# Separate SBUF layouts for the split activations of the first FFN, the mixer and the second FFN, with the hidden tiles and small tensors moved

A Trainium2 kernel in raw Bass, reviewed for correctness before it was run.

## The reference

~~~python
import math
import jax, jax.numpy as jnp
from jax import lax
import numpy as np
D_MODEL = 2048
BATCH = 1
SEQ = 256
DEPTH = 1
N_META = 16
D_FF = 5632
EPS = 1e-6
HG_HEADS = 12
HG_DK = 128
HG_DV = 128
HG_K = HG_HEADS * HG_DK
HG_WIDTH = HG_HEADS * HG_DV
HG_CHUNK = 64
S5_GROUP = 16
S5_GROUPS = 32
S5_WIDTH = S5_GROUP * S5_GROUPS
S5_STATE = 64
DT_MIN = 1e-3
DT_MAX = 1e-1
IN_COLS = 3 * HG_K + HG_WIDTH + S5_WIDTH + 2 * D_MODEL
kernel_name = "hybrid_hgrn2_s5_macaron_meta"
def _rms_norm(x, g):
    xf = x.astype(jnp.float32)
    y = xf * lax.rsqrt(jnp.mean(xf * xf, axis=-1, keepdims=True) + EPS)
    return (y * g.astype(jnp.float32)).astype(x.dtype)
def _swiglu(x, w_gate, w_up, w_down):
    return (jax.nn.silu(x @ w_gate) * (x @ w_up)) @ w_down
def _split_points():
    sizes = (HG_K, HG_K, HG_WIDTH, HG_WIDTH, S5_WIDTH, D_MODEL)
    return [int(v) for v in np.cumsum(sizes)]
def _hgrn2_chunkwise(q, logf, k, v):
    B, L, H, DK = q.shape
    DV = v.shape[-1]
    n = L // HG_CHUNK
    def to_chunks(a):
        return a.reshape(B, n, HG_CHUNK, H, a.shape[-1]).swapaxes(0, 1)
    causal = jnp.tril(jnp.ones((HG_CHUNK, HG_CHUNK), bool))[None, :, :, None, None]
    def step(S, inp):
        qi, gi, ki, vi = inp
        b = jnp.cumsum(gi, axis=1)
        b_last = b[:, -1]
        o_inter = jnp.einsum('bthk,bhkv->bthv', qi * jnp.exp(b), S)
        diff = b[:, :, None] - b[:, None, :]
        decay = jnp.exp(jnp.where(causal, diff, -jnp.inf))
        attn = jnp.einsum('bthk,bshk,btshk->btsh', qi, ki, decay)
        o_intra = jnp.einsum('btsh,bshv->bthv', attn, vi)
        k_dec = ki * jnp.exp(b_last[:, None] - b)
        S_new = jnp.exp(b_last)[..., None] * S + jnp.einsum('bchk,bchv->bhkv', k_dec, vi)
        return S_new, o_inter + o_intra
    S0 = jnp.zeros((B, H, DK, DV), jnp.float32)
    _, o = lax.scan(step, S0, tuple(map(to_chunks, (q, logf, k, v))))
    return o.swapaxes(0, 1).reshape(B, L, H, DV)
def _s5_scan(u, lam_re, lam_im, log_step, b_re, b_im, c_re, c_im, d_skip):
    f32 = jnp.float32
    lr, li = lam_re.astype(f32), lam_im.astype(f32)
    dt = jnp.exp(log_step.astype(f32))[:, None]
    mag = jnp.exp(lr * dt)
    abar_re, abar_im = mag * jnp.cos(li * dt), mag * jnp.sin(li * dt)
    num_re, num_im = abar_re - 1.0, abar_im
    den = lr * lr + li * li
    coef_re = (num_re * lr + num_im * li) / den
    coef_im = (num_im * lr - num_re * li) / den
    br, bi = b_re.astype(f32), b_im.astype(f32)
    bbar_re = coef_re[..., None] * br - coef_im[..., None] * bi
    bbar_im = coef_re[..., None] * bi + coef_im[..., None] * br
    bu_re = jnp.einsum('blgp,gnp->blgn', u, bbar_re)
    bu_im = jnp.einsum('blgp,gnp->blgn', u, bbar_im)
    a_re = jnp.broadcast_to(abar_re, bu_re.shape)
    a_im = jnp.broadcast_to(abar_im, bu_im.shape)
    def combine(e1, e2):
        ar1, ai1, br1, bi1 = e1
        ar2, ai2, br2, bi2 = e2
        return (ar2 * ar1 - ai2 * ai1,
                ar2 * ai1 + ai2 * ar1,
                ar2 * br1 - ai2 * bi1 + br2,
                ar2 * bi1 + ai2 * br1 + bi2)
    _, _, xr, xi = lax.associative_scan(combine, (a_re, a_im, bu_re, bu_im), axis=1)
    y = (jnp.einsum('gpn,blgn->blgp', c_re.astype(f32), xr)
         - jnp.einsum('gpn,blgn->blgp', c_im.astype(f32), xi))
    return y + d_skip.astype(f32) * u
def _mixer(u, lb, w_in, hg_norm, hg_w_proj, s5_lam_re, s5_lam_im, s5_log_step,
           s5_b_re, s5_b_im, s5_c_re, s5_c_im, s5_d, s5_w_glu_a, s5_w_glu_b, w_out):
    f32 = jnp.float32
    B, L, _ = u.shape
    proj = u @ w_in
    q, f_logit, i_in, g_out, s5_u, gate_hg, gate_s5 = jnp.split(proj, _split_points(), axis=-1)
    qh = (jax.nn.silu(q.astype(f32)) * HG_DK ** -0.5).reshape(B, L, HG_HEADS, HG_DK)
    f = lb + (1.0 - lb) * jax.nn.sigmoid(f_logit.astype(f32))
    logf = jnp.log(f).reshape(B, L, HG_HEADS, HG_DK)
    kh = (1.0 - f).reshape(B, L, HG_HEADS, HG_DK)
    vh = i_in.astype(f32).reshape(B, L, HG_HEADS, HG_DV)
    pad = HG_CHUNK - N_META
    padw = ((0, 0), (pad, 0), (0, 0), (0, 0))
    o = _hgrn2_chunkwise(jnp.pad(qh, padw), jnp.pad(logf, padw),
                         jnp.pad(kh, padw), jnp.pad(vh, padw))[:, pad:]
    o = o * lax.rsqrt(jnp.mean(o * o, axis=-1, keepdims=True) + EPS)
    o = o.reshape(B, L, HG_WIDTH) * hg_norm.astype(f32) * jax.nn.silu(g_out.astype(f32))
    y_hg = o.astype(u.dtype) @ hg_w_proj
    us = s5_u.astype(f32).reshape(B, L, S5_GROUPS, S5_GROUP)
    ys = _s5_scan(us, s5_lam_re, s5_lam_im, s5_log_step, s5_b_re, s5_b_im,
                  s5_c_re, s5_c_im, s5_d)
    z = jax.nn.gelu(ys.reshape(B, L, S5_WIDTH)).astype(u.dtype)
    y_s5 = (z @ s5_w_glu_a) * jax.nn.sigmoid(z @ s5_w_glu_b)
    merged = jax.nn.sigmoid(gate_hg) * y_hg + jax.nn.sigmoid(gate_s5) * y_s5
    return merged @ w_out
def setup_inputs(seed: int = 0) -> dict:
    key = jax.random.key(seed)
    ks = jax.random.split(key, 32)
    f32 = jnp.float32
    def nrm(k, shape, scale):
        return jax.random.normal(k, shape, f32) * scale
    def gain(k, shape):
        return 1.0 + 0.02 * jax.random.normal(k, shape, f32)
    Ld = DEPTH
    n_idx = jnp.arange(S5_STATE, dtype=f32)
    return {
        "x": nrm(ks[0], (BATCH, SEQ, D_MODEL), 1.0),
        "meta_tokens": nrm(ks[1], (N_META, D_MODEL), 1.0),
        "norm_ffn1": gain(ks[2], (Ld, D_MODEL)),
        "ffn1_w_gate": nrm(ks[3], (Ld, D_MODEL, D_FF), D_MODEL ** -0.5),
        "ffn1_w_up": nrm(ks[4], (Ld, D_MODEL, D_FF), D_MODEL ** -0.5),
        "ffn1_w_down": nrm(ks[5], (Ld, D_FF, D_MODEL), D_FF ** -0.5),
        "norm_mix": gain(ks[6], (Ld, D_MODEL)),
        "w_in": nrm(ks[7], (Ld, D_MODEL, IN_COLS), D_MODEL ** -0.5),
        "hg_lower_bounds": nrm(ks[8], (Ld + 1, HG_K), 0.1),
        "hg_norm": gain(ks[9], (Ld, HG_WIDTH)),
        "hg_w_proj": nrm(ks[10], (Ld, HG_WIDTH, D_MODEL), HG_WIDTH ** -0.5),
        "s5_lam_re": -0.5 + nrm(ks[11], (Ld, S5_GROUPS, S5_STATE), 0.01),
        "s5_lam_im": math.pi * n_idx + nrm(ks[12], (Ld, S5_GROUPS, S5_STATE), 0.01),
        "s5_log_step": jax.random.uniform(ks[13], (Ld, S5_GROUPS), f32,
                                          math.log(DT_MIN), math.log(DT_MAX)),
        "s5_b_re": nrm(ks[14], (Ld, S5_GROUPS, S5_STATE, S5_GROUP), (2 * S5_GROUP) ** -0.5),
        "s5_b_im": nrm(ks[15], (Ld, S5_GROUPS, S5_STATE, S5_GROUP), (2 * S5_GROUP) ** -0.5),
        "s5_c_re": nrm(ks[16], (Ld, S5_GROUPS, S5_GROUP, S5_STATE), (2 * S5_STATE) ** -0.5),
        "s5_c_im": nrm(ks[17], (Ld, S5_GROUPS, S5_GROUP, S5_STATE), (2 * S5_STATE) ** -0.5),
        "s5_d": nrm(ks[18], (Ld, S5_GROUPS, S5_GROUP), 1.0),
        "s5_w_glu_a": nrm(ks[19], (Ld, S5_WIDTH, D_MODEL), S5_WIDTH ** -0.5),
        "s5_w_glu_b": nrm(ks[20], (Ld, S5_WIDTH, D_MODEL), S5_WIDTH ** -0.5),
        "w_out": nrm(ks[21], (Ld, D_MODEL, D_MODEL), D_MODEL ** -0.5),
        "norm_ffn2": gain(ks[22], (Ld, D_MODEL)),
        "ffn2_w_gate": nrm(ks[23], (Ld, D_MODEL, D_FF), D_MODEL ** -0.5),
        "ffn2_w_up": nrm(ks[24], (Ld, D_MODEL, D_FF), D_MODEL ** -0.5),
        "ffn2_w_down": nrm(ks[25], (Ld, D_FF, D_MODEL), D_FF ** -0.5),
        "norm_final": gain(ks[26], (D_MODEL,)),
    }
def reference(x, meta_tokens, norm_ffn1, ffn1_w_gate, ffn1_w_up, ffn1_w_down, norm_mix,
              w_in, hg_lower_bounds, hg_norm, hg_w_proj, s5_lam_re, s5_lam_im, s5_log_step,
              s5_b_re, s5_b_im, s5_c_re, s5_c_im, s5_d, s5_w_glu_a, s5_w_glu_b, w_out,
              norm_ffn2, ffn2_w_gate, ffn2_w_up, ffn2_w_down, norm_final):
    B = x.shape[0]
    meta = jnp.broadcast_to(meta_tokens.astype(x.dtype)[None], (B, N_META, D_MODEL))
    h = jnp.concatenate([meta, x], axis=1)
    lbs = jnp.cumsum(jax.nn.softmax(hg_lower_bounds.astype(jnp.float32), axis=0), axis=0)
    for l in range(DEPTH):
        h = h + 0.5 * _swiglu(_rms_norm(h, norm_ffn1[l]), ffn1_w_gate[l], ffn1_w_up[l], ffn1_w_down[l])
        mix = _mixer(_rms_norm(h, norm_mix[l]), lbs[l], w_in[l], hg_norm[l], hg_w_proj[l],
                     s5_lam_re[l], s5_lam_im[l], s5_log_step[l], s5_b_re[l], s5_b_im[l],
                     s5_c_re[l], s5_c_im[l], s5_d[l], s5_w_glu_a[l], s5_w_glu_b[l], w_out[l])
        h = h + mix.astype(h.dtype)
        h = h + 0.5 * _swiglu(_rms_norm(h, norm_ffn2[l]), ffn2_w_gate[l], ffn2_w_up[l], ffn2_w_down[l])
    return _rms_norm(h, norm_final)[:, N_META:]
_drawn_inputs = setup_inputs
def setup_inputs(seed=0):
    import zlib
    import numpy as np
    out = dict(_drawn_inputs(seed))
    spreads = {}
    factors = {'meta_tokens': 2.78,
     'norm_ffn1': 6.141,
     'norm_mix': 5.666,
     'hg_lower_bounds': 8.0,
     'hg_norm': 21.989,
     's5_lam_re': 64.0,
     's5_lam_im': 40.184,
     's5_log_step': 41.8,
     's5_b_re': 56.968,
     's5_b_im': 56.792,
     's5_c_re': 56.224,
     's5_c_im': 55.656,
     'norm_ffn2': 23.826,
     'norm_final': 8.408}
    for name, (base, spread) in spreads.items():
        noise = np.random.default_rng([zlib.crc32(name.encode()), seed]).standard_normal(out[name].shape)
        drawn = base * np.exp(spread * noise) if base else spread * noise
        out[name] = __import__('jax').numpy.asarray(drawn.astype(out[name].dtype))
    for name, factor in factors.items():
        out[name] = (out[name] * factor).astype(out[name].dtype)
    return out
~~~

## The kernel before

This version passed the check below.

Parts that the change does not touch are left out, as marked.

~~~python
import concourse.bass as bass
from concourse import mybir
from contextlib import ExitStack
P = 128
D = 2048
DT = D // P
META, SEQ = 16, 256
T = META + SEQ
PITCH = 320
DMA_SCRATCH = 1024
FF = 5632
HEADS, DK = 12, 128
HG = HEADS * DK
GROUPS, GP, STATE = 32, 16, 64
S5W = GROUPS * GP
UT = S5W // P
ST = GROUPS * STATE // P
SPU = ST // UT
EPS = 1e-6
LEVELS = 8
SLOTS = 6
KT, NC = 4, 256
RING = 4
LEAD = 3
FF_BLOCKS = FF // NC
HALVES = (12, 10)
HT = HALVES[0] * 2
HG_BLOCKS = HG // NC
U_BLOCK = 4 * HG_BLOCKS
GATE_BLOCK = U_BLOCK + S5W // NC
GATES = 2 * D // NC
GA = 6
GB = GATES - GA
PAIRED = HEADS - 1
FFN_QUADS = 2 * FF_BLOCKS + 2 * (FF // (KT * P))
Q_U = FFN_QUADS
Q_SCAN = Q_U + S5W // NC
Q_REST = Q_SCAN + ST
Q_HEADS = Q_REST + 3 * HG_BLOCKS - ST
Q_GLU = Q_HEADS + HG_BLOCKS + GATES
Q_PROJ = Q_GLU + 4 * (S5W // (KT * P))
Q_OUT = Q_PROJ + 2 * (HG // (KT * P))
Q_FFN2 = Q_OUT + 2 * (D // (KT * P))
UNITS = 4 * (Q_FFN2 + FFN_QUADS)
PASS_GLU, PASS_PROJ, PASS_OUT, PASS_FFN2 = 4, 8, 10, 12
PASSES_BEFORE = (0, PASS_GLU, PASS_FFN2, 16)
NORM_BANK = (7, 7, 7)
M_HEADS = 20
M_GLU = M_HEADS + HG_BLOCKS + GATES
GLU_BANK = (0, 4, 0, 4) + 3 * (2, 6, 0, 4)
GLU_FREE = {v: 4 * PASS_GLU + (v - 2 if v < 4 else v - 4) + 1 for v in (2, 3, *range(6, 16))}
PROJ_FREE = tuple(4 * PASS_GLU + 12 + GLU_BANK[12:].index(2 * j) + 1 for j in range(4))
PI = 3.14159265358979
TWO_PI_PARTS = (6.28125, 0.0019340515136718750, 1.2556659146e-06)
INV_TWO_PI = 0.15915494309189535
ROUNDER = 12582912.0
GELU_A, GELU_B = 0.044715, 1.5957691216057308
class Tally:
    def __init__(self, engine, sem):
        self.engine, self.sem, self.base, self.n = engine, sem, 0, 0
    def __call__(self, ins):
        ins.then_inc(self.sem, 1)
        self.n += 1
    def join(self):
        self.engine.wait_ge(self.sem, self.base + self.n)
    def turn(self, i, per):
        self.start, self.per = self.n + (self.base if isinstance(self.base, int) else 0), per
        self.base, self.n = i * per + self.start, 0
    def done(self, times):
        assert self.n == self.per, (self.n, self.per)
        self.base, self.n = self.start + times * self.per, 0
def program(nc, hT, gains, ffn1, w_in, hg_lb, hg_norm, w_proj, s5v, s5b, s5c, s5d, w_glu, w_out, ffn2, outT):
    f32, f32r, i32 = mybir.dt.float32, mybir.dt.float32r, mybir.dt.int32
    bf16 = mybir.dt.bfloat16
    ALU, ACT, AX = mybir.AluOpType, mybir.ActivationFunctionType, mybir.AxisListType
    MUL, ADD, SUB = ALU.mult, ALU.add, ALU.subtract
    ds = bass.ds
    top = ExitStack()
    with top:
        def sem(name):
            return top.enter_context(nc.semaphore(name))
        def sb(name, shape, dt=f32):
            return top.enter_context(nc.sbuf_tensor(name, shape, dt))
        raw = sb("raw", [P, RING, KT, NC])
        w_hi = sb("w_hi", [P, RING, KT, NC], f32r)
        lb = sb("lb", [P, 2, HEADS])
        hgn = sb("hgn", [P, HEADS])
        dsk = sb("dsk", [P, UT])
        w_lo = sb("w_lo", [P, RING, KT, NC], f32r)
        h = sb("h", [P, DT, T])
        ss = sb("ss", [P, 2, 2])
        x_home = sb("x_home", [P, DT * 2 * PITCH], f32r)
        xs = x_home[:, :].rearrange("p (k s t) -> p k s t", k=DT, s=2)
        xq = x_home[:, 56:56 + DT * 2 * SEQ].rearrange("p (k s t) -> p k s t", k=DT, s=2)
        gain = sb("gain", [P, 4, DT])
        ones = sb("ones", [P, P])
        ident = sb("ident", [P, P])
        scr = sb("scr", [P, 6, T])
        mag = sb("mag", [P, ST])
        small = sb("small", [P, 4])
        spare = sb("spare", [P, 1])
        ps = top.enter_context(nc.psum_tensor("ps", [P, 8, 512], f32))
        def at(offset, name, shape, dt=f32):
            with ExitStack() as c:
                if offset:
                    c.enter_context(nc.sbuf_tensor("below_" + name, [P, offset], f32))
                return c.enter_context(nc.sbuf_tensor(name, shape, dt))
        HID = 2 * HT * PITCH
        TAB = HID + 2016
        hs = at(0, "hs", [P, HT, 2, PITCH], f32r)
        hq = at(56, "hq", [P, HT, 2, SEQ], f32r)
        def x_side(index, side):
            return xq[:, :, side, :] if index == 2 else xs[:, :, side, 0:T]
        def h_side(f, side):
            return hq[:, :, side, :] if f else hs[:, :, side, 0:T]
        sv = at(HID, "sv", [P, 14, ST])
        lbt = at(HID + 1760, "lbt", [P, 3, HEADS])
        bd = at(HID + 224, "bd", [P, 2, ST, 2 * GP])
        btmp = at(HID + 1248, "btmp", [P, ST * 32])
        bprod = at(HID + 1760, "bprod", [P, ST, GP])
        e_re = at(TAB, "e_re", [P, ST, T])
        e_im = at(TAB + ST * T, "e_im", [P, ST, T])
        bt = at(TAB + 2 * ST * T, "bt", [P, UT, 2, P])
        cd = at(TAB + 2 * ST * T + 1024, "cd", [P, ST, 2, 2 * GP])
        QFV = 3 * HEADS * T
        qfv = at(0, "qfv", [P, 3 * HEADS, T])
        ys = at(QFV, "ys", [P, UT, SEQ])
        U5 = QFV + UT * SEQ
        u5 = at(U5, "u5", [P, UT, T])
        st_u = at(8 * T, "st_u", [P, 2, SEQ], f32r)
        st_b = at(10 * T, "st_b", [P, 2, 2, P], f32r)
        past_meta = at(U5 + UT * T, "past_meta", [P, 2, ST, META])
        st_c = at(U5 + UT * T + T + 256, "st_c", [P, SPU, 2, 2 * GP])
        sx = at(U5 + UT * T + T + 512, "sx", [P, SPU, 2, SEQ])
        inv = at(U5 + UT * T + T + 512 + SPU * 2 * SEQ, "inv", [P, T])
        assert U5 + UT * T + 2 * T + 512 + SPU * 2 * SEQ <= TAB
        gates_a = at(QFV, "gates_a", [P, 2 * GA, SEQ])
        zs = at(QFV + 3072, "zs", [P, UT, 2, SEQ], f32r)
        z_hi, z_lo = zs[:, :, 0, :], zs[:, :, 1, :]
        gout = at(QFV + 5120, "gout", [P, HEADS, SEQ])
        HD = QFV + 5120 + 3072
        qs = at(HD, "qs", [P, LEVELS + 1, SEQ])
        ks = at(HD + 2304, "ks", [P, LEVELS, T])
        fm = at(HD + 2304 + 2176, "fm", [P, 544])
        v_four = at(HD + 5024, "v_four", [P, P])
        mask = at(HD + 6560, "mask", [P, SLOTS, P], bf16)
        dmask = at(HD + 5408, "dmask", [P, SLOTS, 32], bf16)
        prod = at(HD + 5536, "prod", [P, 2, SLOTS, 32])
        dia = at(HD + 5920, "dia", [P, 2, 32])
        sgs = at(HD + 6048, "sgs", [P, 2, SEQ])
        zg = at(U5, "zg", [P, UT, SEQ])
        att = at(HD + 6560, "att", [P, 3, P])
        att_m = at(HD + 6944, "att_m", [P, 2, P])
        v_tok = at(HD + 7200, "v_tok", [P, 2, P])
        v_meta = at(HD + 7456, "v_meta", [P, P])
        inv_seq = at(HD + 7584, "inv_seq", [P, SEQ])
        assert HD + 7584 + SEQ <= TAB + 2 * ST * T + 2048
        o_hi = at(0, "o_hi", [P, HEADS, T], f32r)
# ... lines 159 to 164 left out
        last_four = at(HD + 2 * D, "last_four", [P, 4, SEQ])
        raw_ready = [sem(f"raw_ready{j}") for j in range(RING)]
        hi_ready = sem("hi_ready")
        lo_ready = sem("lo_ready")
# ... lines 169 to 261 left out
        def _(sp):
            def load(j, w, group, col, u):
                if not isinstance(u, int) or u >= RING:
                    sp.wait_ge(lo_ready, u + 1)
                packed, across = w
                sp.dma_start(raw[:, j:j + 1, :, :].rearrange("p a t n -> p a (t n)"),
                             packed[ds(group * across + col, 1), :, :].rearrange("u p x -> p u x")).then_inc(raw_ready[j], 16)
            def column_block(w, col, q, before=None):
                for j in range(4):
                    if before:
                        before(j)
                    load(j, w, j, col, 4 * q + j)
            def passes(w, first_group, groups, q):
                for p in range(2):
# ... lines 276 to 278 left out
                    q += groups
                return q
            def load_x(k0, k1, landed):
                sp.dma_start(h[:, k0:k1, :], hT[:, k0:k1, :]).then_inc(landed, 16)
            def load_first(w_gate, w_up):
                first_unit = w_gate[0][0].rearrange("p (k n) -> p k n", n=NC)
                sp.dma_start(raw[:, 0, 0:1, :], first_unit[:, 0:1, :]).then_inc(w_first, 16)
                load_x(0, 1, x_first)
                load_x(1, KT, x_in[0])
                sp.dma_start(raw[:, 0, 1:KT, :], first_unit[:, 1:KT, :]).then_inc(raw_ready[0], 16)
                for g in range(4):
                    if g:
                        load_x(4 * g, 4 * g + 4, x_in[g])
                        load(2 * g % RING, w_gate, g, 0, 2 * g)
                    load((2 * g + 1) % RING, w_up, g, 0, 2 * g + 1)
            def load_small(j):
                if j == 0:
# ... lines 296 to 308 left out
            def ffn(w_gate, w_up, w_down, q):
                first = 0
                for blocks in HALVES:
                    peeled = 1 if q == 0 else 0
                    if peeled:
                        load_first(w_gate, w_up)
                        column_block(w_gate, 1, 2, load_small)
                        column_block(w_up, 1, 3)
                    with sp.Fori(2 * peeled, blocks) as b:
                        column_block(w_gate, b + first, b * 2 + q)
                        column_block(w_up, b + first, b * 2 + q + 1)
                    q += 2 * blocks
                    q = passes(w_down, first // 2, blocks // 2, q)
                    first += blocks
            def columns(first, n, q):
                with sp.Fori(0, n) as b:
                    column_block(w_in, b + first, b + q)
            ffn(*ffn1, 0)
            columns(U_BLOCK, 2, Q_U)
            with sp.Fori(0, UT) as ut:
                column_block(w_in, ut, ut * SPU + Q_SCAN)
                for jj in range(1, SPU):
                    column_block(w_in, ut * 3 + HG_BLOCKS + jj - 1, ut * SPU + Q_SCAN + jj)
            columns(UT, HG_BLOCKS - UT, Q_REST)
            columns(3 * HG_BLOCKS, HG_BLOCKS, Q_HEADS)
            columns(GATE_BLOCK, GATES, Q_HEADS + HG_BLOCKS)
            for v in range(16):
                load(v % 4, w_glu[v % 2], 0, v // 2, 4 * Q_GLU + v)
            passes(w_proj, 0, HG // (KT * P), Q_PROJ)
            passes(w_out, 0, D // (KT * P), Q_OUT)
            ffn(*ffn2, Q_FFN2)
            out = outT
            for c in range(4):
                sp.wait_ge(y_left, c + 1)
                sp.dma_start(out[0:P, 512 * c:512 * c + 512], y_tok[:, 0, 512 * c:512 * c + 512]).then_inc(stored[c], 16)
            for c in range(4):
                sp.wait_ge(stored[c], 16)
        @block.tensor
        def _(pe):
            pe.sem_inc(unit_done, RING)
            pe.sem_inc(bu_done, 1)
            pe.sem_inc(cx_done, 1)
            def keep_warm(n, bank):
                for _ in range(n):
                    pe.matmul(ps[:, bank, 0:P], ones[:, :], ones[:, :], start=True, stop=True)
            def unit(j, u, banks, n, rhs, start, stop, need=None, wide=False, by_tile=False):
                first = isinstance(u, int) and u < RING
                if not first:
                    pe.wait_ge(lo_ready, u + RING + 1)
                by_column = [(c, k) for c in range(2) for k in range(KT)]
                by_row = [(c, k) for k in range(KT) for c in range(2)]
                for c, k in by_column if need is None else by_row:
                    if need is not None and c == 0:
                        pe.wait_ge(x_ready, need + k + 1)
                    if first and c == 0 and u == 0 and k == 1:
                        keep_warm(5, 7)
                    if first and c == 0 and u == 0 and k < KT - 1:
                        pe.wait_ge(first_lo, k + 1)
                    elif first and c == 0 and u and k == 0:
                        pe.wait_ge(first_lo, KT - 1 + u)
                    elif first and c == 0 and k == (KT // 2 if u else KT - 1):
                        pe.wait_ge(lo_ready, u + RING + 1)
                    out = ps[:, banks + c, 0:n]
                    hi, lo = w_hi[:, j, k, c * P:(c + 1) * P], w_lo[:, j, k, c * P:(c + 1) * P]
                    xh, xl, x = rhs(k)
                    if wide:
                        pe.matmul(ps[:, banks + c, 0:2 * n].rearrange("p (s t) -> p s t", s=2), hi, x,
                                  start=start and k == 0, stop=False)
                    else:
                        pe.matmul(out, hi, xh, start=start and k == 0, stop=False)
                        pe.matmul(out, hi, xl, start=False, stop=False)
                    last = pe.matmul(out, lo, xh, start=False, stop=stop and k == KT - 1)
                    if by_tile and c == 0 and k == KT - 1:
                        last.then_inc(tile_done, 1)
                last.then_inc(unit_done, 1)
            def halves_of(x):
                return x[:, 0, :], x[:, 1, :], x
            def rows(parts, first, c0, n):
                return lambda k: halves_of(parts[:, first + k, :, c0:c0 + n])
            def column_block(q, banks, c0, x_need, between=None, fresh=False, wide=False, parts=xs):
                skipped = 0 if parts is xq else c0
                for j in range(4):
                    by_tile = fresh
                    if not by_tile:
                        pe.wait_ge(x_ready, x_need + 4 * j + 4)
                    unit(j, 4 * q + j, banks, T - c0, rows(parts, 4 * j, skipped, T - c0), j == 0, j == 3,
                         x_need + 4 * j if by_tile else None, wide)
                    if between:
                        between(j)
            def one_pass(index, q, groups, parts, c0, n, need, free=None, wide=False, final=False):
                def quad(g, start, stop):
                    need(g)
                    for j in range(4):
                        if start and free:
                            free(j)
                        if start and index:
                            pe.wait_ge(pair_out, PROJ_FREE[j] if index == PASS_PROJ else 4 * (index - 1) + j + 1)
                        def rhs(k):
                            if parts is None:
                                kk = ds(g * 4 + k, 1)
                                return (o_hi[:, kk, 0:n].rearrange("p a t -> p (a t)"),
                                        o_lo[:, kk, :].rearrange("p a t -> p (a t)"), None)
                            if isinstance(g, int):
                                return halves_of(parts[:, 4 * g + k, :, c0:c0 + n])
                            return halves_of(parts[:, ds(g * 4 + k, 1), :, c0:c0 + n].rearrange("p a s t -> p (a s) t"))
                        unit(j, (g + q) * 4 + j, 2 * j, n, rhs, start, stop,
                             wide=wide and not (final and j == 3), by_tile=final and stop and j == 3)
                quad(0, True, groups == 1)
                if groups > 2:
                    with pe.Fori(1, groups - 1) as g:
                        quad(g, False, False)
                if groups > 1:
                    quad(groups - 1, False, True)
            def norm(index, c0):
                if index:
                    pe.wait_ge(pair_out, 4 * PASSES_BEFORE[index])
                pe.wait_ge(folded, index + 1)
                pe.matmul(ps[:, NORM_BANK[index], 0:T - c0], ones[:, :], scr[:, 4, c0:T], start=True, stop=True)\
                    .then_inc(sq_used, 1)
            def last_norm():
                def sums(k, start, stop):
                    for b in range(2):
                        ins = pe.matmul(ps[:, 2 + b, 511:512], scr[:, k, META + b * P:META + (b + 1) * P], ones[:, 0:1],
                                        start=start, stop=stop)
                    return ins
                pe.wait_ge(pair_out, 4 * PASSES_BEFORE[3] - 2)
                pe.wait_ge(tile_sq, 1)
                sums(2, True, False)
                pe.wait_ge(folded, 4)
                sums(4, False, False)
                pe.wait_ge(sq_ready, 8 * 3 + 8)
                sums(3, False, True).then_inc(sq_used, 1)
                for q4 in range(4):
                    if q4 < 3:
# ... lines 443 to 453 left out
            def ffn(f, c0, q):
                first, index = 0, f * PASS_FFN2
                for blocks in HALVES:
# ... lines 457 to 459 left out
                    def first_blocks():
                        pe.wait_ge(gated, 1)
                        pe.wait_ge(hidden, 1)
                        for u in range(2 * RING):
                            g, s = u // 2, u % 2
                            unit(u % RING, u, 2 * s, T, rows(xs, 4 * g, 0, T), g == 0, g == 3, 4 * g)
                        column_block(2, 4, 0, 0, lambda j: norm(0, 0) if j == 0 else None)
                        pe.wait_ge(hidden, 2)
                        column_block(3, 2, 0, 0)
                    def block(b, mean=False):
                        pe.wait_ge(gated, b + done + 1)
                        column_block(b * 2 + q, 0, c0, f * 2 * DT, fresh=mean, wide=f == 1, parts=(xs, xq)[f])
                        if mean:
                            norm(2 * f, c0)
                        pe.wait_ge(hidden, b + done + 1)
                        column_block(b * 2 + q + 1, 2, c0, f * 2 * DT, wide=f == 1, parts=(xs, xq)[f])
                    peeled = 0 if first else 1
                    if peeled:
# ... lines 478 to 481 left out
                    for p in range(2):
                        def free(j):
                            if j < 2:
                                pe.wait_ge((gated, hidden)[j], 1 + done + blocks)
                        one_pass(index, q, blocks // 2, (hs, hq)[f], 0, T - c0,
                                 lambda g: pe.wait_ge(h_ready, g * 2 + done + 2), None if p else free, f == 1,
                                 bool(f and first and p))
# ... lines 489 to 495 left out
            pe.wait_ge(pair_out, 4 * PASS_GLU - 2)
            column_block(Q_U, 0, 0, DT, lambda j: norm(1, 0) if j == 1 else None, fresh=True)
            pe.wait_ge(bbar_ready, 1)
            for ut in range(UT):
# ... lines 500 to 502 left out
            last.then_inc(bt_psum, 1)
            column_block(Q_U + 1, 2, 0, DT)
            def project_meta():
                pe.wait_ge(bt_out, 1)
# ... lines 507 to 532 left out
            def scan_blocks(ut, before):
                for jj in range(SPU):
# ... lines 535 to 537 left out
                    if jj == 1 and before is None:
                        pe.wait_ge(meta_taken, 1)
                    def between(j, jj=jj):
                        if j == 0 and jj == 0:
                            if before is None:
# ... lines 543 to 545 left out
                        if j == 1 and jj == 0:
                            if before is None:
                                project_in(ut)
                            else:
                                project_out(before)
                    column_block(ut * SPU + Q_SCAN + jj, 2 * (jj % 2), 0 if jj else META, DT, between, wide=not jj)
            scan_blocks(0, None)
            with pe.Fori(1, UT) as ut:
                scan_blocks(ut, ut - 1)
            pe.wait_ge(block_out, 17)
            column_block(Q_U + 18, 0, META, DT, lambda j: project_out(UT - 1) if j == 1 else None, wide=True)
            pe.wait_ge(bu_taken, ST + 1)
            column_block(Q_U + 19, 4, META, DT, wide=True)
            pe.wait_ge(ys_done, UT + 1)
            def score(hd):
# ... lines 561 to 585 left out
            def mix(hd):
                pe.wait_ge(att_ready, hd + 1)
                pe.wait_ge(v_ready, hd + 1)
                pe.matmul(ps[:, 2, 0:P], att[:, 0, :], v_tok[:, 0, :], start=True, stop=False)
                pe.matmul(ps[:, 2, 0:P], att_m[:, 0, :], v_meta[:, :], start=False, stop=True)
                pe.matmul(ps[:, 2, P:2 * P], att[:, 1, :], v_tok[:, 1, :], start=True, stop=False)
                pe.matmul(ps[:, 2, P:2 * P], att[:, 2, :], v_tok[:, 0, :], start=False, stop=False)
                pe.matmul(ps[:, 2, P:2 * P], att_m[:, 1, :], v_meta[:, :], start=False, stop=True).then_inc(o_done, 1)
            def back(hd):
                pe.wait_ge(on_ready, hd + 1)
# ... lines 596 to 598 left out
            def head(hd):
                score(hd)
                pe.wait_ge(block_out, hd * 2 + M_HEADS - 1)
                column_block(hd * 2 + Q_HEADS, 0, META, DT, lambda j: mix(hd) if j == 2 else None, wide=True)
                pe.wait_ge(block_out, hd * 2 + M_HEADS)
                column_block(hd * 2 + Q_HEADS + 1, 4, META, DT, lambda j: back(hd) if j == 0 else None, wide=True)
            def glu(v):
                if v in GLU_FREE:
# ... lines 607 to 627 left out
            for p in range(2):
                one_pass(PASS_OUT + p, Q_OUT + 4 * p, 4, xq, 0, SEQ, lambda g: pe.wait_ge(m_ready, g * 2 + 2),
                         wide=not p)
            ffn(1, META, Q_FFN2)
            last_norm()
        @block.scalar
        def _(act):
# ... lines 635 to 637 left out
            def split(q, j):
                slot = (j + LEAD) % 4
                if isinstance(q, int) and 4 * q + j + LEAD >= UNITS:
                    return
                q1 = q + (j + LEAD) // 4
                act.wait_ge(raw_ready[slot], q1 * 16 + 16)
# ... lines 644 to 682 left out
            def last_gain(k):
# ... lines 684 to 686 left out
                ins.then_inc(gained, 1)
            def ffn(f, c0, q, between=None):
                first = 0
                for blocks in HALVES:
                    done = f * FF_BLOCKS + first
                    def block(b, mean=False, ahead=0):
                        start = mean and not f
                        if not start:
# ... lines 695 to 718 left out
                    q += 2 * blocks
                    if between and not first:
                        between(0)
                    for p in range(2):
                        def after(j, p=p):
# ... lines 724 to 726 left out
                            if f and k == 7:
                                last_square(1)
                                return
                            square(1 + 2 * f, c0, k)
                            if f and k == 6:
# ... lines 732 to 740 left out
                        q += blocks // 2
                        if between and not first:
                            between(1 + p)
                    first += blocks
            def head_inputs(hd):
                def tile(t):
                    return qfv[:, ds(hd + t, 1), :].rearrange("p a t -> p (a t)")
                act.activation(scr[:, 1, :], tile(HEADS), ACT.Sigmoid).then_inc(f_sig, 1)
                act.activation(scr[:, 0, 0:SEQ], tile(0)[:, META:T], ACT.Sigmoid)
# ... lines 750 to 775 left out
            upper(0, 0, 0)
            for k in range(1, KT):
                act.wait_ge(x_in[0], 16)
                upper(0, 0, k)
                act.wait_ge(raw_ready[0], 16)
                act.activation(w_hi[:, 0, k, :], raw[:, 0, k, :], ACT.Copy).then_inc(first_hi if k < KT - 1 else hi_ready, 1)
            def first_split(u):
                act.wait_ge(raw_ready[u], 16)
                for half in (slice(0, KT // 2), slice(KT // 2, KT)):
                    act.activation(w_hi[:, u, half, :], raw[:, u, half, :], ACT.Copy)\
                        .then_inc(hi_ready if half.start else first_hi, 1)
# ... lines 787 to 868 left out
            def square_o(hd):
                act.wait_ge(o_done, hd + 1)
                for b in range(2):
                    ins = act.activation(scr[:, 3, b * P:(b + 1) * P], ps[:, 2, b * P:(b + 1) * P], ACT.Square,
                                         accum_out=ss[:, 0, b:b + 1])
                ins.then_inc(ss_ready, 1)
            def norm_o(hd):
                act.wait_ge(rr_ready, hd + 1)
                for b in range(2):
                    ins = act.activation(scr[:, 4, b * P:(b + 1) * P], ps[:, 2, b * P:(b + 1) * P], ACT.Copy,
                                         scale=ss[:, 1, b:b + 1])
                ins.then_inc(on_ready, 1)
            def upper_o(hd):
# ... lines 882 to 884 left out
            def beside_head(hd, outs, gates):
# ... lines 886 to 903 left out
                def take_half(c):
                    act.wait_ge(unit_done, (q + c) * 4 + RING + 4)
                    act.wait_ge(block_out, first + M_HEADS + c)
                    if not gates:
# ... lines 908 to 919 left out
            with act.Fori(0, HG_BLOCKS // 2) as hd:
                beside_head(hd, [gout[:, ds(hd * 4 + 2 * c, 2), :] for c in range(2)], False)
            with act.Fori(HG_BLOCKS // 2, (HG_BLOCKS + GA) // 2) as hd:
                beside_head(hd, [gates_a[:, ds(hd * 4 + 2 * c - 2 * HG_BLOCKS, 2), :] for c in range(2)], True)
# ... lines 924 to 928 left out
            def glu_gate(v):
                act.wait_ge(unit_done, 4 * Q_GLU + RING + v + 1)
                out = ps[:, GLU_BANK[v]:GLU_BANK[v] + 2, 0:SEQ]
                act.activation(out, out, ACT.Sigmoid).then_inc(glu_sig, 1)
# ... lines 933 to 947 left out
            for p in range(2):
                def take_merged(j, p=p):
                    act.wait_ge(merged, 4 * p + j + 1)
                    act.activation(xq[:, 8 * p + 2 * j:8 * p + 2 * j + 2, 0, :], ybuf[p][:, 2 * j:2 * j + 2, :],
                                   ACT.Copy).then_inc(mhi_ready, 1)
                plain_pass(Q_PROJ + 3 * p, 3, take_merged)
            def next_x(j):
                if j == 0:
                    act.wait_ge(pair_out, 4 * (PASS_OUT + 1))
                    act.wait_ge(unit_done, 4 * (Q_OUT + 6) + RING)
                for k in (2 * j, 2 * j + 1):
                    upper(2, META, k)
            for p in range(2):
                plain_pass(Q_OUT + 4 * p, 4, lambda j, p=p: square(2, META, 4 * p + j), next_x if p else None)
            act.wait_ge(unit_done, 4 * Q_FFN2 + RING)
            for k in range(DT // 2, DT):
                upper(2, META, k)
# ... lines 965 to 967 left out
            act.wait_ge(sq_used, 4)
            act.activation(ss[:, 0, :], ps[:, 2:4, 511], ACT.Sqrt, bias=small[:, 1:2]).then_inc(root_ready, 1)
            act.wait_ge(rms_inv, 4)
            def store_right(c):
# ... lines 972 to 974 left out
            for q4 in range(4):
                act.wait_ge(turned, 2 * q4 + 2)
                act.activation(y_tok[:, 1, 512 * q4:512 * q4 + 512], ps[:, 4 + q4, :], ACT.Copy, scale=ss[:, 1, 1:2])\
                    .then_inc(y_right, 1)
                if q4:
# ... lines 980 to 984 left out
        def _(dve):
            step = Tally(dve, dve_step)
            tt, ts, stt = dve.tensor_tensor, dve.tensor_scalar, dve.scalar_tensor_tensor
            dve.sem_inc(lo_ready, RING)
            for credit in (gated, hidden, bu_taken, ys_done):
                dve.sem_inc(credit, 1)
            def split(q, j):
# ... lines 992 to 994 left out
                dve.wait_ge(hi_ready, q * 4 + j + LEAD + 1)
                tt(w_lo[:, slot, :, :], raw[:, slot, :, :], w_hi[:, slot, :, :].bitcast(f32), SUB).then_inc(lo_ready, 1)
            def settle(q, j):
                dve.wait_ge(lo_ready, q * 4 + j + LEAD + 1 + RING)
            def root_inverse(index, c0):
                dve.wait_ge(root_ready, index + 1)
# ... lines 1001 to 1016 left out
            def plain_pass(q, groups, take, before=None, beside=None):
# ... lines 1018 to 1021 left out
                for j in range(5):
                    if j:
                        if before:
                            before(j - 1)
                        dve.wait_ge(unit_done, 4 * (q + groups - 1) + RING + j)
                        take(j - 1)
                    if j < 4:
                        split(q + groups - 1, j)
                        if beside:
                            beside(j)
            def ffn(f, c0, q, between=None):
                first = 0
                inverse = scr[:, 5:6, c0:T].broadcast_to([P, 2, T - c0])
                gate, sig = scr[:, 0:2, c0:T], scr[:, 2:4, c0:T]
                for blocks in HALVES:
                    done = f * FF_BLOCKS + first
                    def block(b, mean=False, ahead=0):
                        start = mean and not f
                        at_gate = 4 if not f and not mean and ahead else 0
# ... lines 1041 to 1046 left out
                        if start:
                            split(2, 0)
                        dve.wait_ge(unit_done, RING + 7 if start else b * 8 + RING + 4 * q + 4)
                        if f:
                            tt(gate, ps[:, 0:2, 0:SEQ], inverse, MUL)
# ... lines 1052 to 1065 left out
                        dve.wait_ge(silu, b * 2 + 2 * done + 2)
                        dve.wait_ge(unit_done, b * 8 + RING + 4 * q + 8)
                        if f:
                            tt(sig, ps[:, 2:4, 0:SEQ], gate, MUL)
# ... lines 1070 to 1140 left out
            def first_lower(k):
# ... lines 1142 to 1145 left out
                tt(w_lo[:, 0, k, :], raw[:, 0, k, :], w_hi[:, 0, k, :].bitcast(f32), SUB)\
                    .then_inc(first_lo if k < KT - 1 else lo_ready, 1)
            first_lower(0)
            dve.wait_ge(small_in[0], 16)
# ... lines 1150 to 1153 left out
            def first_split(u):
                for half in (slice(0, KT // 2), slice(KT // 2, KT)):
                    if half.start:
                        dve.wait_ge(hi_ready, u + 1)
                    else:
                        dve.wait_ge(first_hi, KT - 1 + u)
                    tt(w_lo[:, u, half, :], raw[:, u, half, :], w_hi[:, u, half, :].bitcast(f32), SUB)\
                        .then_inc(lo_ready if half.start else first_lo, 1)
# ... lines 1162 to 1191 left out
            dve.wait_ge(rms_inv, 2)
            def take_block(m, out, banks, by):
                n = by.shape[1]
                dve.wait_ge(unit_done, (m + Q_U) * 4 + RING + 4)
                tt(out, ps[:, banks:banks + 2, 0:n], by.unsqueeze(1).broadcast_to([P, 2, n]), MUL).then_inc(block_out, 1)
            def take_wide(m, out, banks, by):
                by = by.unsqueeze(1).broadcast_to([P, 2, SEQ])
                dve.wait_ge(unit_done, (m + Q_U) * 4 + RING + 4)
                step(tt(scr[:, 4:6, META:T], ps[:, banks:banks + 2, SEQ:], by, MUL))
                step(tt(out, ps[:, banks:banks + 2, 0:SEQ], by, MUL))
# ... lines 1202 to 1303 left out
            def level(i):
# ... lines 1305 to 1312 left out
                f_q = fm[:, f_at[i] + skip:f_at[i] + skip + SEQ // m].rearrange("p (b s) -> p b s", s=2)
                def wide(f, nb):
                    return f.unsqueeze(2).broadcast_to([P, nb, m])
                step.join()
# ... lines 1317 to 1439 left out
            def glu_take(v):
                p, j = v // 8, v // 2 % 4
                yy, out = ybuf[p][:, 2 * j:2 * j + 2, :], ps[:, GLU_BANK[v]:GLU_BANK[v] + 2, 0:SEQ]
                if v % 2 == 0:
                    dve.wait_ge(unit_done, 4 * Q_GLU + RING + v + 1)
                    dve.tensor_copy(yy, out).then_inc(pair_out, 1)
                    return
# ... lines 1447 to 1470 left out
            for p in range(2):
                def take_proj(j, p=p):
# ... lines 1473 to 1479 left out
                    dve.wait_ge(mhi_ready, 4 * p + j + 1)
                    tt(xq[:, t:t + 2, 1, :], yy, xq[:, t:t + 2, 0, :].bitcast(f32), SUB).then_inc(m_ready, 1)
                plain_pass(Q_PROJ + 3 * p, 3, take_proj)
            for p in range(2):
# ... lines 1484 to 1510 left out
            dve.wait_ge(root_ready, 4)
            dve.reciprocal(ss[:, 1, :], ss[:, 0, :]).then_inc(rms_inv, 1)
            dve.wait_ge(rms_inv, 4)
            for q4 in range(4):
                dve.wait_ge(turned, 2 * q4 + 1)
                ts(y_tok[:, 0, 512 * q4:512 * q4 + 512], ps[:, q4, :], ss[:, 1, 0:1], None, MUL).then_inc(y_left, 1)
        @block.gpsimd
        def _(pool):
# ... lines 1519 to 1654 left out
            with pool.Fori(0, HEADS) as hd:
# ... lines 1656 to 1658 left out
                chain(tt(ss[:, 1, :], ss[:, 1, :], small[:, 1:2].broadcast_to([P, 2]), ADD))
                tt(ss[:, 1, :], ss[:, 1, :], small[:, 2:3].broadcast_to([P, 2]), ALU.pow).then_inc(rr_ready, 1)
            step.done(HEADS)
def kernel(x, meta_tokens, norm_ffn1, ffn1_w_gate, ffn1_w_up, ffn1_w_down, norm_mix, w_in, hg_lower_bounds, hg_norm,
# ... lines 1663 to 1669 left out
    def tensor(name, a):
        a = np.ascontiguousarray(a)
        arrays[name] = a
        return nc.dram_tensor(name, a.shape, mybir.dt.from_np(a.dtype), kind="ExternalInput").ap()
# ... lines 1674 to 1683 left out
    args = [
# ... lines 1685 to 1699 left out
        nc.dram_tensor("outT", (SEQ, D), mybir.dt.float32, kind="ExternalOutput").ap(),
# ... lines 1701 to 1705 left out
~~~

## The change

The change gives each phase its own packing of the split activations inside the shared `x_home` buffer. The first FFN keeps 640 words per tile through `xs`, the mixer uses a 576-word step through the new view `xp`, and the later phases use the 512-word view `xq` at a new offset. The hidden activations `hs` and `hq` move to new starting offsets, and several small tensors are reordered around `x_home`. `x_side` picks the view for the writers, and the tensor engine's `column_block` now defaults to the mixer's view.

~~~diff
--- before.py
+++ after.py
@@ -5,9 +5,9 @@
 D = 2048
 DT = D // P
 META, SEQ = 16, 256
 T = META + SEQ
-PITCH = 320
+STEP, LOW = 640, 320
 DMA_SCRATCH = 1024
 FF = 5632
 HEADS, DK = 12, 128
 HG = HEADS * DK
@@ -82,36 +82,37 @@
         def sb(name, shape, dt=f32):
             return top.enter_context(nc.sbuf_tensor(name, shape, dt))
         raw = sb("raw", [P, RING, KT, NC])
         w_hi = sb("w_hi", [P, RING, KT, NC], f32r)
+        w_lo = sb("w_lo", [P, RING, KT, NC], f32r)
+        h = sb("h", [P, DT, T])
         lb = sb("lb", [P, 2, HEADS])
         hgn = sb("hgn", [P, HEADS])
         dsk = sb("dsk", [P, UT])
-        w_lo = sb("w_lo", [P, RING, KT, NC], f32r)
-        h = sb("h", [P, DT, T])
-        ss = sb("ss", [P, 2, 2])
-        x_home = sb("x_home", [P, DT * 2 * PITCH], f32r)
+        x_home = sb("x_home", [P, DT * STEP], f32r)
+        xp = x_home[:, 48:48 + DT * 576].rearrange("p (k s t) -> p k s t", k=DT, s=2)
         xs = x_home[:, :].rearrange("p (k s t) -> p k s t", k=DT, s=2)
-        xq = x_home[:, 56:56 + DT * 2 * SEQ].rearrange("p (k s t) -> p k s t", k=DT, s=2)
+        xq = x_home[:, 24:24 + DT * 2 * SEQ].rearrange("p (k s t) -> p k s t", k=DT, s=2)
         gain = sb("gain", [P, 4, DT])
         ones = sb("ones", [P, P])
         ident = sb("ident", [P, P])
         scr = sb("scr", [P, 6, T])
         mag = sb("mag", [P, ST])
+        ss = sb("ss", [P, 2, 2])
         small = sb("small", [P, 4])
         spare = sb("spare", [P, 1])
         ps = top.enter_context(nc.psum_tensor("ps", [P, 8, 512], f32))
         def at(offset, name, shape, dt=f32):
             with ExitStack() as c:
                 if offset:
                     c.enter_context(nc.sbuf_tensor("below_" + name, [P, offset], f32))
                 return c.enter_context(nc.sbuf_tensor(name, shape, dt))
-        HID = 2 * HT * PITCH
+        HID = HT * STEP
         TAB = HID + 2016
-        hs = at(0, "hs", [P, HT, 2, PITCH], f32r)
-        hq = at(56, "hq", [P, HT, 2, SEQ], f32r)
+        hs = at(48, "hs", [P, HT, 2, LOW], f32r)
+        hq = at(80, "hq", [P, HT, 2, SEQ], f32r)
         def x_side(index, side):
-            return xq[:, :, side, :] if index == 2 else xs[:, :, side, 0:T]
+            return xq[:, :, side, :] if index == 2 else (xs, xp)[index][:, :, side, 0:T]
         def h_side(f, side):
             return hq[:, :, side, :] if f else hs[:, :, side, 0:T]
         sv = at(HID, "sv", [P, 14, ST])
         lbt = at(HID + 1760, "lbt", [P, 3, HEADS])
@@ -384,9 +385,9 @@
             def halves_of(x):
                 return x[:, 0, :], x[:, 1, :], x
             def rows(parts, first, c0, n):
                 return lambda k: halves_of(parts[:, first + k, :, c0:c0 + n])
-            def column_block(q, banks, c0, x_need, between=None, fresh=False, wide=False, parts=xs):
+            def column_block(q, banks, c0, x_need, between=None, fresh=False, wide=False, parts=xp):
                 skipped = 0 if parts is xq else c0
                 for j in range(4):
                     by_tile = fresh
                     if not by_tile:
~~~

## The check

The check is the build for the chip, then a run in the instruction-level simulator with its race detector on. The run must end, and the outputs must be finite and agree with the reference within bounds. The ways it can end:

A. it passes
B. a data race: two accesses to the same memory (SBUF, PSUM or DRAM) that nothing orders, a PSUM bank conflict among them
C. a semaphore race: a wait that different increments can meet, or an increment or clear that is not ordered with a wait and can change what the wait sees
D. deadlock or hang: instructions wait on each other for ever, whether the build finds the cycle, the simulator stops, or the run times out
E. NaN or inf turns up in an output or on the way
F. wrong values: finite, but they differ from the reference by more than the check allows
G. a read of memory that was never written or still holds another tile's data, or an access out of bounds
H. the build refuses the kernel: no space, an operand or instruction that the hardware rules do not allow, or a check of the builder such as low-precision accumulation
I. the chip stops the program with an error

## The review, before the run

**Space and views.** `HID = HT * STEP` is 24 · 640 = 15360, as before, so `TAB` and everything above it stay put. `xp` ends at 48 + 16·576 = 9264 and `xq` at 24 + 8192 = 8216, both inside the 10240 words of `x_home`. No visible line still uses `PITCH`.

**`hs` against `sv`.** The declared `hs` now runs to 15408, past `sv` at 15360. The last lower half starts at 48 + 23·640 + 320 = 15088, and only `0:T` of it is accessed. It therefore ends at exactly 15360. `hq` covers 80 to 12368. Safe.

**Operands.** All offsets are whole 4-byte words. No matmul width changes, and the largest, 512 when wide, is one PSUM bank. No bank assignment changes.

**Reuse of `x_home`.** By the visible order, the mixer's `xp` follows the first FFN's column blocks, and the down passes read `hs`. The merged `xq` tiles come after the gate blocks, behind `merged`. `next_x` still waits for `pair_out` and for `unit_done` of `Q_OUT + 6`. Semaphore counts are unchanged.

**Who writes and who reads each view.** The writers of the two FFNs' and the mixer's inputs go through `x_side`: index 0 is `xs`, index 1 is `xp`, index 2 is `xq`; the merged tiles are written straight into `xq`. The readers on the tensor engine include these:
- The peeled units of block 0 use `rows(xs, 4 * g, 0, T)`, which matches.
- The looped FFN blocks pass `parts=(xs, xq)[f]`, which matches.
- The mixer's `column_block(Q_U, ...)`, `scan_blocks` and `head` rely on the default, now `xp`, which matches index 1.
- `first_blocks` also calls `column_block(2, 4, 0, 0, ...)` and `column_block(3, 2, 0, 0)` without `parts`. These are the gate and up projections of block 1 of the first FFN. The diff leaves them alone, so their operand changes from `xs` to `xp`. This is the place that deserves the least trust.

**What those two calls read.** At that point only index 0 has been written, in the `xs` layout. Half m = 2k + s occupies words 320m to 320m + 272, followed by 48 words that nothing visible writes. Through `xp`, half m is read from 48 + 288m for 272 words.
- m = 0 reads 48 to 320, but the data stop at 272. Columns 224 to 271 come from words never written.
- m = 1 reads 336 to 608, but the data stop at 592. Its last 16 columns are unwritten.
- m = 2 reads from 624, so its first 16 columns are unwritten. The rest belongs to tile 1 with tokens shifted by 16.

The path is always taken. The loader peels the same two blocks with `column_block(w_gate, 1, 2, load_small)` and `column_block(w_up, 1, 3)`, and its loop starts at `2 * peeled`.

**Is it a race?** The preceding units wait for `x_ready` up to 12 + 3 + 1 = 16, so every index-0 write is ordered before these reads. The next writes to `x_home` come much later. The reads are ordered, so a race report is unlikely.

**Does anything fill the gaps?** `x_home` has its own allocation, and the `at(...)` tensors are placed after all the `sb` tensors. No visible code clears it, and earlier no reader touched the gaps. The simulator's fill there is NaN. The very first matmul of `column_block(2, ...)` takes it as its moving operand and puts NaN into bank 4. The gate path carries it through the sigmoid into `hs`, and the down projection spreads it into `h`. If the gaps held finite data, block 1 would still use the wrong tiles and tokens, so the values would be wrong.

The remaining doubt is whether the tool names this as NaN or as a read of unwritten memory.

A 4%, B 4%, C 1%, D 1%, E 51%, F 9%, G 27%, H 3%, I 0%.

Forecast: E

## The result

The version read memory that it had not written, or went out of bounds.

~~~text
RuntimeError: Attempt to read data for sbuf tensor x_home (id: 13) accessed memory that's partially uninitialized
~~~

## The repair

A later version passed the same check. Against the failing version:

~~~diff
--- before.py
+++ after.py
@@ -458,21 +458,21 @@
                     done = f * FF_BLOCKS + first
                     if index:
                         pe.wait_ge(pair_out, 4 * index - 2)
                     def first_blocks():
                         pe.wait_ge(gated, 1)
                         pe.wait_ge(hidden, 1)
                         for u in range(2 * RING):
                             g, s = u // 2, u % 2
                             unit(u % RING, u, 2 * s, T, rows(xs, 4 * g, 0, T), g == 0, g == 3, 4 * g)
-                        column_block(2, 4, 0, 0, lambda j: norm(0, 0) if j == 0 else None)
+                        column_block(2, 4, 0, 0, lambda j: norm(0, 0) if j == 0 else None, parts=xs)
                         pe.wait_ge(hidden, 2)
-                        column_block(3, 2, 0, 0)
+                        column_block(3, 2, 0, 0, parts=xs)
                     def block(b, mean=False):
                         pe.wait_ge(gated, b + done + 1)
                         column_block(b * 2 + q, 0, c0, f * 2 * DT, fresh=mean, wide=f == 1, parts=(xs, xq)[f])
                         if mean:
                             norm(2 * f, c0)
                         pe.wait_ge(hidden, b + done + 1)
                         column_block(b * 2 + q + 1, 2, c0, f * 2 * DT, wide=f == 1, parts=(xs, xq)[f])
                     peeled = 0 if first else 1
                     if peeled:
~~~

## Why

The fault is a changed default argument that two calls inherited without being edited. The line `def column_block(..., parts=xs)` became `parts=xp`. The mixer's calls were meant to follow it, because index 1 of `x_side` now writes through `xp`. In `first_blocks`, however, `column_block(2, 4, 0, 0, lambda j: norm(0, 0) if j == 0 else None)` and `column_block(3, 2, 0, 0)` also passed no `parts`. They belong to block 1 of the first FFN, whose input is written as index 0, through `xs`.

Both views lie over `x_home` with different steps. Number the halves m = 2k + s, where k is the tile and s is 0 for the upper part and 1 for the lower. Through `xs`, half m occupies words 320m to 320m + 272, followed by 48 words that no visible line has written at that stage. Through `xp`, half m is read from 48 + 288m for 272 words.

Order of events:
- The peeled units read `rows(xs, 4 * g, 0, T)`, which matches the writer and raises nothing.
- `column_block(2, ...)` follows. Its first unit has `need` None, so it runs by column and starts with c = 0, k = 0. The first matmul takes `xh`, half 0.
- That operand covers words 48 to 320. Words 48 to 271 were written (224 columns) and 272 to 319 were not (48 columns). A partly written operand of `x_home` is what the message names: "partially uninitialized".

Before the change the default was `xs`, which served both index 0 and index 1, so leaving `parts` out was harmless.

The repair adds `parts=xs` to each of these two calls and does nothing else. With it, half m is again read from 320m for 272 words, which are the words that index 0 wrote. This cures the cause rather than silencing the check, since block 1 now multiplies the right tiles and tokens, and the repaired version also passed the comparison with the reference. Filling the gaps with zeros would have silenced the report while leaving shifted data in the product (not run).

The repair does not touch the rest of the change: the reordered small tensors, the new offsets of `hs`, `hq` and `xq`, the 576-word step of `xp`, and the choice of view in `x_side`. All of it stands in the version that passed, so none of it fails by itself. The mixer's calls still use the default `xp`, correctly.

The message gives the tensor but not the instruction. That the first matmul of `column_block(2, ...)` raised it follows from the order of the code. `column_block(3, 2, 0, 0)` carries the same fault but comes later, and how it would have failed alone was not run.

## On a chip

It would do harm on a chip too. By the code's addresses, the gate and up projections of block 1 in the first FFN would multiply leftover gap bytes and tiles or tokens displaced by the different step, so the output would be wrong. This rests on the arithmetic of the two views; what the gap words would hold on a chip is not shown.

## The review in hindsight

The review named the cause but chose another letter. It went through the peeled units and the calls of `column_block`, found the two first-FFN calls without `parts`, and worked out that half 0 is read from 48 to 320 while the data stop at 272. That comparison of readers with writers decided the cause, and it was right.

The step that went wrong follows the remark on the NaN fill: "The very first matmul of `column_block(2, ...)` takes it as its moving operand and puts NaN into bank 4." It assumed that the simulator lets the operand through and complains only about a later value. Nothing in the code supports that. The review had already shown that the first event is a read of words never written, which the check lists as a failure of its own. The read precedes any NaN that it could produce, and that order favoured G. The review did name this doubt and gave G 27%.

## What to carry to other kernels

When a change gives a helper's default argument a new meaning, list every call that omits the argument and decide for each which value it needs; the calls that matter are often outside the diff. When one buffer gets several packed views, match each read with the view that last wrote it and compare start, step and length in words. A read through a view with another step can reach padding that the writer skipped, and in this run the simulator reported it as a read of uninitialized memory, not as a NaN.
